# A change to a kernel

A Trainium2 kernel in raw Bass. Each change is traced through the code before it is run; then its result is given, and at the end why.

## The inputs

From the reference program:

~~~python
D_MODEL = 1024
BATCH = 1
SEQ = 512
DEPTH = 1
SSM_WIDTH = D_MODEL // 2
ATTN_WIDTH = D_MODEL - SSM_WIDTH
SSM_GROUP = 16
SSM_GROUPS = SSM_WIDTH // SSM_GROUP
SSM_STATE = 64
DT_MIN = 1e-3
DT_MAX = 1e-1
DA_HEADS = 4
DA_VDIM = ATTN_WIDTH // DA_HEADS
DA_QKDIM = DA_VDIM // 2
Q_BLOCK = 128
ROPE_THETA = 10000.0
MEM_LEN = 256
X_HEADS = 4
X_HEAD_DIM = D_MODEL // X_HEADS
N_EXPERTS = 64
TOP_K = 8
N_EXPERT_GROUPS = 8
TOPK_GROUPS = 4
D_EXPERT = D_MODEL // 4
D_SHARED = D_EXPERT
ROUTED_SCALE = 2.5
MOE_BLOCK = 128
EPS = 1e-6
kernel_name = "hybrid_s5_diffattn_moe_layer"
~~~

The reference program's inputs, by name, type and shape:

~~~text
x: float32 [1, 512, 1024]
mem: float32 [1, 256, 1024]
positions: int32 [1, 512]
g_mix: float32 [1, 1024]
w_in: float32 [1, 1024, 2048]
a_re: float32 [1, 32, 64]
a_im: float32 [1, 32, 64]
log_dt: float32 [1, 32]
b_re: float32 [1, 32, 64, 16]
b_im: float32 [1, 32, 64, 16]
c_re: float32 [1, 32, 16, 64]
c_im: float32 [1, 32, 16, 64]
d_skip: float32 [1, 512]
w_glu: float32 [1, 512, 512]
g_ssm_out: float32 [1, 512]
lam_q1: float32 [1, 64]
lam_k1: float32 [1, 64]
lam_q2: float32 [1, 64]
lam_k2: float32 [1, 64]
g_sub: float32 [1, 128]
w_out: float32 [1, 1024, 1024]
g_x: float32 [1, 1024]
g_mem: float32 [1, 1024]
wq_x: float32 [1, 1024, 1024]
wk_x: float32 [1, 1024, 1024]
wv_x: float32 [1, 1024, 1024]
wo_x: float32 [1, 1024, 1024]
g_ffn: float32 [1, 1024]
w_router: float32 [1, 1024, 64]
router_bias: float32 [1, 64]
w_gate: float32 [1, 64, 1024, 256]
w_up: float32 [1, 64, 1024, 256]
w_down: float32 [1, 64, 256, 1024]
ws_gate: float32 [1, 1024, 256]
ws_up: float32 [1, 1024, 256]
ws_down: float32 [1, 256, 1024]
g_final: float32 [1024]
~~~

## The kernel

This version passes the check below. Parts that the changes do not touch are left out, as marked.

~~~python
import math
from contextlib import ExitStack
import numpy as np
import concourse.bass as bass
from concourse import mybir
ALU = mybir.AluOpType
ACT = mybir.ActivationFunctionType
AX = mybir.AxisListType
F32 = mybir.dt.float32
I32 = mybir.dt.int32
U32 = mybir.dt.uint32
P = 128
D = 1024
S = 512
NT = S // P
# ... lines 16 to 26 left out
DE = 256
# ... lines 28 to 41 left out
C_ID, C_ONE, C_CAUSAL, C_FREQ, C_SLOT, C_BEFORE, C_FOLD, C_KEY, C_EPS = 0, 128, 192, 320, 352, 356, 420, 484, 485
# ... lines 43 to 135 left out
def hybrid_layer(nc, t, consts, out):
    ctx = ExitStack()
    def sb(name, shape, dt=F32):
        return ctx.enter_context(nc.sbuf_tensor(name, shape, dt))
    def sem(name):
        return ctx.enter_context(nc.semaphore(name))
    h = sb("h", [P, NT, D])
    tok = sb("tok", [P, NT * D])
    act_t = sb("act_t", [P, NC_D * S])
    z = sb("z", [P, NT * 2048])
    dw = sb("dw", [P, 3, 2048])
    ring = sb("ring", [P, 4, 6144])
    cst = sb("cst", [P, NCONST])
    pcol = sb("pcol", [P, NROWS])
    gcat = sb("gcat", [P, NC_D])
    st = sb("st", [P, 96])
    ti = sb("ti", [P, 8], I32)
    ps = ctx.enter_context(nc.psum_tensor("ps", [P, 8, 512], F32))
    tok3 = tok[:].rearrange("p (i d) -> p i d", i=NT)
    at3 = act_t[:].rearrange("p (c n) -> p c n", c=NC_D)
    z3 = z[:].rearrange("p (i d) -> p i d", i=NT)
    ringf = ring[:].rearrange("p a b -> p (a b)")
    ident = cst[:, C_ID:C_ID + P]
    ones = cst[:, C_ONE:C_ONE + NE]
    fold = cst[:, C_FOLD:C_FOLD + NE]
    causal = cst[:, C_CAUSAL:C_CAUSAL + P]
    def view(base, off, *dims):
        n = int(np.prod(dims))
        v = base[:, off:off + n]
        names = "abcd"[:len(dims)]
        if len(dims) == 1:
            return v
        return v.rearrange("p (%s) -> p %s" % (" ".join(names), " ".join(names)),
                           **{k: d for k, d in zip(names, dims)})
    K = 256
    bp = view(ringf, 0, 2, NPR, P)
    cab = [view(ringf, 16 * K, NPR, 2, P), view(ringf, 32 * K, NPR, 2, P)]
    toep = view(ringf, 48 * K, G, P)
    t1 = view(ringf, 64 * K, 2048)
    sx = [view(ringf, 64 * K, NPR, NCH), view(ringf, 68 * K, NPR, NCH)]
    ya = ringf[:, 72 * K:80 * K]
    small = view(ya, 0, 8, 256)
    braw, bbar = [small[:, 0, :], small[:, 1, :]], [small[:, 2, :], small[:, 3, :]]
    ccol = [small[:, 4, :], small[:, 5, :]]
    cz = [small[:, 0:2, :], small[:, 6:8, :]]
    craw = [small[:, 6, :], small[:, 7, :]]
    kvx = ringf[:, 80 * K:96 * K]
    prow = kvx[0:96, 4096 - P:4096]
    ab = [view(kvx, 0, 2048), view(kvx, 8 * K, 2048)]
    un2 = kvx[0:NCH, :]
    tr = [view(kvx, 0, NPR, NCH), view(kvx, 4 * K, NPR, NCH)]
    magt = view(kvx, 8 * K, NPR, NCH)
    tr2 = view(kvx, 12 * K, NPR, NCH)
    un = tok[0:NCH, :].rearrange("p (s d) -> p s d", s=CH)
    ut = view(act_t, 0, G, NCH)
# ... lines 191 to 196 stand in the diff
    kt = view(ringf, 8 * K, HEADS, S)
    wt = view(act_t, 0, 2, NT, P)
    gl = [view(ringf, (16 + i * 8) * K, NT, SW) for i in range(4)]
    ygt = view(ringf, 64 * K, 4, S)
    dsk = z3[:, 0, SW:2 * SW]
    mem_junk = view(ringf, 8 * K, 2, D)
    memt = view(ya, 0, NC_D, MEM)
    kx = view(kvx, 0, NC_D, MEM)
    vx = view(kvx, 8 * K, 2, D)
    qx = view(z, 0, NC_D, S)
    pt = view(z, 16 * K, 8, S)
    pcr = view(ya, 0, 2, 4, MEM)
    st2 = sb("st2", [P, 64])
    rs_x, rs_q, rs_m = st2[:, 44:48], st2[:, 48:52], st2[:, 52:56]
    csl = sb("csl", [P, max(2 * NT * DQ // 2, NLATE + NE)])
    csn = csl[:, 0:2 * NT * DQ // 2].rearrange("p (t i f) -> p t i f", t=2, i=NT)
    rsc = view(ringf, 0, 512)
    sm = sb("sm", [P, 24, 16])
    pw = sb("pw", [P, 2, 9, 16])
    pup = view(ringf, 4 * K, 2, 8, 16)
    tg = nc.dram_tensor("normed_tokens", (S, D), F32, kind="Internal").ap()
    yr = nc.dram_tensor("expert_rows", (S * TOPK, D), F32, kind="Internal").ap()
    tvd = nc.dram_tensor("slot_values", (NE, S), F32, kind="Internal").ap()
    blocks = []
    def half_blocks(name, ncb):
        w = t[name][0]
        for cb in range(ncb):
            for hf in range(2):
                src = w[hf * 512:(hf + 1) * 512, cb * 512:(cb + 1) * 512].rearrange("(c p) n -> p c n", p=P)
                blocks.append((name, cb, hf, [(lambda v: v.rearrange("p (c n) -> p c n", c=4), src)]))
    half_blocks("w_in", 4)
    blocks.append(("mem", 0, 0, [(lambda v: v.rearrange("p (m d) -> p m d", m=2),
                                  t["mem"][0].rearrange("(m p) d -> p m d", p=P))]))
    half_blocks("wk_x", 2)
    half_blocks("wv_x", 2)
    blocks.append(("w_glu", 0, 0, [(lambda v: v.rearrange("p (c n) -> p c n", c=4),
                                    t["w_glu"][0].rearrange("(c p) n -> p c n", p=P))]))
    for part, rows in enumerate((slice(SW, D), slice(0, SW))):
        for cb in range(2):
            src = t["w_out"][0][rows, cb * 512:(cb + 1) * 512].rearrange("(c p) n -> p c n", p=P)
            blocks.append(("w_out", part, cb, [(lambda v: v.rearrange("p (c n) -> p c n", c=4), src)]))
    half_blocks("wq_x", 2)
    half_blocks("wo_x", 2)
    for hf in range(2):
        blocks.append(("ws_gu", 0, hf, [
            (lambda v, j=j: v.rearrange("p (c j n) -> p c j n", c=4, j=2)[:, :, j, :],
             t[nm][0][hf * 512:(hf + 1) * 512, :].rearrange("(c p) n -> p c n", p=P))
            for j, nm in enumerate(("ws_gate", "ws_up"))]))
    blocks.append(("ws_down", 0, 0, [(lambda v: v.rearrange("p (c n) -> p c n", c=2),
                                      t["ws_down"][0].rearrange("(c p) n -> p c n", p=P))]))
    index = {b[:3]: i for i, b in enumerate(blocks)}
    dw_loaded = [sem(f"dw_loaded{i}") for i in range(3)]
    dw_target, run = [], [0, 0, 0]
    for i, b in enumerate(blocks):
# ... lines 251 to 346 left out
    s_orde = sem("row_order_by_token_evac")
# ... lines 348 to 353 left out
    s_tab = sem("slot_tables_ready")
    s_sh = sem("shared_filled")
    s_shs = sem("shared_silu_ready")
    s_shh = sem("shared_hidden_ready")
    s_sht = sem("shared_turned")
    s_she = sem("shared_turned_evac")
# ... lines 360 to 363 left out
    s_tvc = sem("slot_values_copied")
# ... lines 365 to 385 left out
    for name, cb, hf, _ in blocks:
# ... lines 387 to 405 left out
    sha = view(tok, 0, NT, DE)
    shat = view(tok, D, 2, S)
# ... lines 408 to 416 left out
    keys, above, earlier = smf[0:NE, 128:192], smf[0:NE, 192:256], smf[0:NE, 0:NE]
# ... lines 418 to 460 left out
        after = [x for x in range(NE) if LAST_ROUND[x] > r]
# ... lines 462 to 491 left out
    def _(sp):
        sp.dma_start(cst[:], consts[:, 0:NCONST]).then_inc(s_x[0], 16)
        for hf in range(2):
            cols = slice(hf * 512, (hf + 1) * 512)
            sp.dma_start(h[:, :, cols], t["x"][0].rearrange("(i p) d -> p i d", p=P)[:, :, cols]).then_inc(s_x[hf], 16)
# ... lines 497 to 558 left out
        sp.wait_ge(s_tvc, 2)
# ... lines 560 to 563 left out
        sp.wait_ge(s_tab, 1)
# ... lines 565 to 616 left out
        for i in range(NT):
            for n in range(2):
                cols = slice(n * 512, (n + 1) * 512)
                sp.wait_ge(s_fin, 2 * i + n + 1)
                sp.dma_start(out[0, i * P:(i + 1) * P, cols], h[:, i, cols]).then_inc(s_out, 16)
        sp.wait_ge(s_out, 16 * 2 * NT)
    @block.tensor
    def _(pe):
        def turn(done, n_tok, src, waits, chunks=range(NC_D)):
            for c in chunks:
                for i in range(n_tok):
                    for s, v in waits(c, i):
                        pe.wait_ge(s, v)
                    ins = pe.transpose(ps[:, c, i * P:(i + 1) * P], src[:, i, c * P:(c + 1) * P], ident)
# ... lines 631 to 661 left out
        pe.transpose(ps[:, 7, 0:NROWS], prow[0:NROWS, :], ident[0:NROWS, 0:NROWS]).then_inc(s_pc, 1)
# ... lines 663 to 669 left out
        for cb in range(4):
            if cb == 0:
                waits = []
            elif cb == 1:
                pe.wait_ge(s_par, 16 * 17)
                for ri in range(2):
                    for kk in range(2):
                        ins = pe.transpose(ps[:, 7, (ri * 2 + kk) * P:(ri * 2 + kk + 1) * P],
                                           craw[ri][:, kk * P:(kk + 1) * P], ident)
# ... lines 679 to 705 left out
        for n in range(8):
# ... lines 707 to 711 left out
            for k in range(4 * q, 4 * q + 4):
                ins = pe.transpose(ps[:, (n + 2) % 8, (k % 4) * P:(k % 4 + 1) * P], ab[ri][:, k * P:(k + 1) * P], ident)
# ... lines 714 to 716 left out
        for b in range(4):
            for c in (2 * b, 2 * b + 1):
                for m in range(2):
                    ins = pe.transpose(ps[:, 2 + b, (c % 2) * MEM + m * P:(c % 2) * MEM + (m + 1) * P],
                                       memn[:, m, c * P:(c + 1) * P], ident)
            ins.then_inc(s_mt, 1)
        pe.wait_ge(s_un2, 1)
        for g in range(G):
# ... lines 725 to 728 left out
            ins = pe.transpose(ps[:, LATE_BANKS[g // 8], (g % 8) * NCH:(g % 8 + 1) * NCH], un2[:, g * P:(g + 1) * P],
                               ident[0:NCH, 0:NCH])
# ... lines 731 to 740 left out
        for w in range(2):
            for hd in range(HEADS):
# ... lines 743 to 746 left out
                for i in range(NT):
                    ins = pe.transpose(ps[:, 2 + hd, i * P:(i + 1) * P],
                                       z3[:, i, SW * (1 + w) + hd * P:SW * (1 + w) + (hd + 1) * P], ident)
# ... lines 750 to 793 left out
        def scores(u):
# ... lines 795 to 797 left out
            for m in range(2):
                rows = slice(m * DQ, (m + 1) * DQ)
# ... lines 800 to 802 left out
        def turn_weights(u):
# ... lines 804 to 807 left out
            for j in range(i + 1):
                ins = pe.transpose(ps[:, 4 + u % 2, j * P:(j + 1) * P],
                                   z3[:, 2 * (u % 2), 2 * SW + j * P:2 * SW + (j + 1) * P], ident)
# ... lines 811 to 833 left out
        def turn_gelu(c):
# ... lines 835 to 839 left out
            for i in range(NT):
                ins = pe.transpose(ps[:, 7, i * P:(i + 1) * P], gl[0][:, i, c * P:(c + 1) * P], ident)
# ... lines 842 to 856 left out
        def turn_half(bank0, src, ready):
            for c in range(4):
                for i in range(NT):
                    if c == 0:
                        pe.wait_ge(ready, i + 1)
                    ins = pe.transpose(ps[:, bank0 + c, i * P:(i + 1) * P], src[:, i, c * P:(c + 1) * P], ident)
                ins.then_inc(s_tf, 1)
        def out_part(part, cb, bank0, bank_waits=()):
# ... lines 865 to 881 left out
        for cb in range(2):
# ... lines 883 to 893 left out
        def cross_turn(i):
            pe.wait_ge(s_w, NU + i + 1)
            for q in range(8):
                ins = pe.transpose(ps[:, 2 * i + q // 4, (q % 4) * P:(q % 4 + 1) * P],
                                   pcr[:, i % 2, q // 2, (q % 2) * P:(q % 2 + 1) * P], ident)
                if q % 4 == 3:
                    ins.then_inc(s_wtf, 1)
        def cross_out(half, heads):
            cols = slice(half * 256, (half + 1) * 256)
            pe.wait_ge(s_wte, NU + 4 * (half + 1))
            for hd in heads:
                for b in range(2):
                    for m in range(2):
                        ins = pe.matmul(ps[:, 4 * half + hd, b * 256:(b + 1) * 256],
                                        vx[:, m, hd * 256 + b * P:hd * 256 + (b + 1) * P], pt[:, 2 * hd + m, cols],
# ... lines 909 to 918 left out
        cross_turn(3)
        cross_out(0, range(2, 4))
        cross_out(1, range(4))
        for cb in range(2):
            dense([("wo_x", cb, 0), ("wo_x", cb, 1)], 4 * cb, NT, tokens_lhs, weight_rhs, s_wox,
                  bank_waits=[[(s_coea, 2), (s_coev, 2)], [], [(s_coea, 4), (s_coev, 4)], []] if cb == 0 else ())
        turn(s_tf, NT, h, lambda c, i: [(s_h2, c + 4)] if c % 4 == 0 and i == 0 else [])
        pe.wait_ge(s_tea, 16)
        pe.wait_ge(s_tev, 16)
        pe.wait_ge(s_rt, 16 * 4)
        for c in range(NC_D):
            rows = slice((c % 2) * NE, (c % 2 + 1) * NE)
            ins = pe.matmul(ps[rows, 1, :], wr[:, c, :], at3[:, c, :], start=(c < 2), stop=(c >= NC_D - 2))
        ins.then_inc(s_lg, 1)
        def logits():
            pe.wait_ge(s_sgm, 1)
            for i in range(NT):
                ins = pe.matmul(ps[:, 0, i * NE:(i + 1) * NE], half_logits[:, i * P:(i + 1) * P], fold,
                                start=True, stop=True)
            ins.then_inc(s_lg, 1)
        def slot_values():
            pe.wait_ge(s_cnt, 1)
            for i in range(NT):
                ins = pe.matmul(ps[0:NE, 0, 0:NE], ones, scr[:, 3, i * NE:(i + 1) * NE],
                                start=(i == 0), stop=(i == NT - 1))
            for i in range(NT):
                ins = pe.matmul(ps[0:NE, 0, NE:NE + 1], scr[:, 3, i * NE:(i + 1) * NE], ones[:, 0:1],
                                start=(i == 0), stop=(i == NT - 1))
            ins.then_inc(s_cntf, 1)
            pe.wait_ge(s_cnt, 2)
            for i in range(NT):
                ins = pe.transpose(ps[0:NE, 1, i * P:(i + 1) * P], scr[:, 7, i * NE:(i + 1) * NE], ident)
            ins.then_inc(s_vt, 1)
        def row_order():
            pe.wait_ge(s_cnt, 3)
            pe.matmul(ps[0:NE, 2, :], earlier, tv[0:NE, :], start=True, stop=True).then_inc(s_cntf, 1)
            for i in range(NT):
                ins = pe.matmul(ps[:, 3, i * NE:(i + 1) * NE], tv[0:NE, i * P:(i + 1) * P], earlier,
                                start=True, stop=True)
            ins.then_inc(s_ord, 1)
        def expert_ids():
            pe.wait_ge(s_cnti, 1)
            pe.matmul(ps[0:1, 0, 2 * NE:2 * NE + TO_LOW], exp_of[0:NE, 0:1], place[:, 0:TO_LOW], start=True, stop=True)
            pe.matmul(ps[0:1, 0, 2 * NE + TO_LOW:3 * NE], exp_of[0:NE, 0:1], place[:, 2 * NR + FROM_HIGH:3 * NR],
                      start=True, stop=True).then_inc(s_srf, 1)
        def tables(bank, *columns):
            for span in columns:
                for q, k, lo, hi in table_spans(span):
                    ins = pe.matmul(ps[q * QW:(q + 1) * QW, bank, lo:hi], ts_[0:NE, k * QW:(k + 1) * QW],
                                    place[:, q * NR + lo:q * NR + hi], start=True, stop=True)
            ins.then_inc(s_srf, 1)
        def low_tables():
            pe.wait_ge(s_srt, 1)
            tables(0, (FROM_HIGH, TO_LOW))
# ... lines 973 to 1001 stand in the diff
                                    start=(c == 0), stop=(c == 1))
                ins.then_inc(s_shd, 1)
        pe.wait_ge(s_srt, 2)
        tables(3, (0, FROM_HIGH), (TO_LOW, NR))
        def down(j, waits):
            for s, v in waits:
                pe.wait_ge(s, v)
            for n in range(2):
                for c in range(2):
                    ins = pe.matmul(ps[:, 5 + n, :], htt[j % 2][:, c, :], ring_wd(j)[:, c, n * 512:(n + 1) * 512],
                                    start=(c == 0), stop=(c == 1))
            ins.then_inc(e_y, 1)
        def column_tiles(r):
            kind, xs, _ = UNITS[r]
            width = {"F": P, "G": P, "H": 2 * QW, "M": 2 * QW, "T": QW, "U": QW}[kind]
            return [(slice(n * width, (n + 1) * width), xs[n * width // QW]) for n in range(P // width)]
        def round_gate_up(r):
            for x in range(NE):
                if FIRST_ROUND[x] == r:
                    pe.wait_ge(ring_gu[BUF[x]], 32 * NTH[x])
            pe.wait_ge(e_xt, r + 1)
            if r == 1:
                pe.wait_ge(s_tab, 3)
            for c in range(NC_D):
                for rows, x in column_tiles(r):
                    ins = pe.matmul(ps[rows, 2 + r % 2, :], xtt[r % 2][:, c, rows], ring_wgu(BUF[x])[:, :, c, :],
                                    start=(c == 0), stop=(c == NC_D - 1))
            ins.then_inc(e_gu, 1)
        def round_down(r):
            for x in range(NE):
                if FIRST_ROUND[x] == r:
                    pe.wait_ge(ring_dn[BUF[x]], 16 * NTH[x])
            pe.wait_ge(e_hte, r + 1)
            if r:
                pe.wait_ge(e_ye, r)
            else:
                pe.wait_ge(s_h3, 2 * NT)
            for n in range(2):
                for c in range(2):
                    for rows, x in column_tiles(r):
                        ins = pe.matmul(ps[rows, 5 + n, :], htt[r % 2][:, c, rows],
                                        ring_wd(BUF[x])[:, c, n * 512:(n + 1) * 512], start=(c == 0), stop=(c == 1))
            ins.then_inc(e_y, 1)
        def turn_hidden(r):
            pe.wait_ge(e_hid, r + 1)
            if r == 0:
                pe.wait_ge(s_h3, NT + 1)
            for c in range(2):
                ins = pe.transpose(ps[:, 4, c * P:(c + 1) * P], hid[r % 2][:, c:DE:2], ident)
            ins.then_inc(e_ht, 1)
        def expert(e, j, it, held, first=False, last=False):
            pe.wait_ge(ring_gu[j], it * 32 + 32 * (held + 1))
            pe.wait_ge(e_xt, e + 1)
            for c in range(NC_D):
# ... lines 1056 to 1058 left out
            if not last:
                pe.wait_ge(xg_ld[(j + 1) % 4], it * 16 + 16 * (NR // 4 + 1 + (j + 1) // 4))
                for c in range(NC_D):
                    ins = pe.transpose(ps[:, c // 4, (c % 4) * P:(c % 4 + 1) * P],
                                       xg[(j + 1) % 4][:, c:D:NC_D], ident)
# ... lines 1064 to 1068 left out
            for c in range(2):
                ins = pe.transpose(ps[:, 4, c * P:(c + 1) * P], hid[j % 2][:, c:DE:2], ident)
            ins.then_inc(e_ht, 1)
        def one_pass(p):
            base, itb = p * NE + NR, p * (NE // 4)
            pe.wait_ge(xg_ld[0], p * (4 * NE) + 16 * (NR // 4 + 1))
            for c in range(NC_D):
                ins = pe.transpose(ps[:, c // 4, (c % 4) * P:(c % 4 + 1) * P], xg[0][:, c:D:NC_D], ident)
# ... lines 1077 to 1085 left out
        for r in range(NR):
            round_gate_up(r)
            if r + 1 < NR:
                turn_tokens(r + 1)
# ... lines 1090 to 1093 left out
        def sum_right_halves(loads, rounds):
            for i in range(NT):
                pe.matmul(ps[:, i, :], ident, h[:, i, 512:D], start=True, stop=False)
# ... lines 1097 to 1116 left out
        with pe.Else():
            with pe.Fori(0, PASSES) as p:
                pe.wait_ge(s_srt, p + 3)
                pe.sem_inc(s_pc, 1)
                pe.transpose(ps[:, 0, 0:NE], pass_ts[0:NE, :], ident[0:NE, 0:NE]).then_inc(s_srf, 1)
                pe.wait_ge(s_tab, p + 4)
# ... lines 1123 to 1125 left out
    def _(act):
# ... lines 1127 to 1140 left out
        def turned(first, gain, n_tok, dst):
            for c in range(0, NC_D, 2):
                act.wait_ge(s_tf, first + c + 1)
                if gain is None:
                    act.activation(dst[:, c, :], ps[:, c, 0:n_tok], ACT.Copy).then_inc(s_tea, 1)
                else:
                    act.activation(dst[:, c, :], ps[:, c, 0:n_tok], ACT.Copy, scale=gain[:, c:c + 1]).then_inc(s_tea, 1)
# ... lines 1148 to 1156 left out
        link(act.activation(pcol[:], ps[:, 7, 0:NROWS], ACT.Copy))
        act.activation(gcat[:, 0:4], pcol[:, R_GSSM:R_GSSM + 4], ACT.Copy).then_inc(s_pce, 1)
        turned(0, pcol[:, R_GMIX:R_GMIX + 8], S, at3)
        squares(0, NT, h, tok3, D, [[(s_x[0], 32), (s_x[1], 16)]] + [[]] * 3)
        roots(1, slice(0, NT), slice(8, 8 + NT))
# ... lines 1162 to 1172 left out
        for i in range(NT):
# ... lines 1174 to 1176 left out
            act.activation(z3[:, i, 0:SW], ps[:, i, :], ACT.Copy, scale=rs_x[:, i:i + 1]).then_inc(s_zu, 1)
        act.wait_ge(s_pc, 2)
        for ri in range(2):
            for kk in range(2):
                act.activation(ccol[ri][:, kk * P:(kk + 1) * P], ps[:, 7, (ri * 2 + kk) * P:(ri * 2 + kk + 1) * P],
                               ACT.Copy).then_inc(s_bce, 1)
        act.wait_ge(s_zero, 2)
        for ri in range(2):
            act.wait_ge(s_ca, ri + 1)
            src = (t1, ab[1])[ri]
            for a in range(2):
                rows = slice(a * NS, (a + 1) * NS)
                for q in range(2):
                    act.activation(cab[ri][rows, 8 * q:8 * q + 8, a, :],
                                   src[rows, q * 1024:(q + 1) * 1024].rearrange("p (k n) -> p k n", k=8),
                                   ACT.Copy).then_inc(s_cab, 1)
        squares(4, 2, memn, mem_junk, D, [[(dw_loaded[I_MEM % 3], dw_target[I_MEM])], []])
        roots(2, slice(4, 6), slice(12, 14))
        for i in range(NT):
            act.wait_ge(s_z, 12 + i + 1)
            act.activation(z3[:, i, 3 * SW:4 * SW], ps[:, 4 + i, :], ACT.Copy, scale=rs_x[:, i:i + 1]).then_inc(s_zu, 1)
        act.wait_ge(s_zero, 3)
        act.wait_ge(s_k, 1)
        for q in range(4):
            act.activation(toep_parts[q][0], toep_parts[q][1], ACT.Copy).then_inc(s_ke, 1)
        for k in range(4):
            act.wait_ge(s_abt, k + 1)
            act.activation(bp[:, 0, 4 * k:4 * k + 4, :], ps[:, 2 + k, :].rearrange("p (k n) -> p k n", k=4), ACT.Copy
# ... lines 1205 to 1207 left out
        act.activation(un2[:, 0:2048].rearrange("n (g s c) -> n s g c", g=16, s=CH),
                       un.rearrange("n s (g c) -> n s g c", g=G)[:, :, 0:16, :], ACT.Copy).then_inc(s_un2, 1)
        for q in range(4):
            act.wait_ge(s_ut, q + 1)
            act.activation(ut[:, 8 * q:8 * q + 8, :], ps[:, LATE_BANKS[q], :].rearrange("p (g n) -> p g n", g=8), ACT.Copy
                           ).then_inc(s_ute, 1)
        for c in range(NC_D):
            act.wait_ge(s_mt, c // 2 + 1)
            act.activation(memt[:, c, :], ps[:, 2 + c // 2, (c % 2) * MEM:(c % 2 + 1) * MEM], ACT.Copy,
                           scale=pcol[:, R_GMEM + c:R_GMEM + c + 1]).then_inc(s_mte, 1)
        for q in range(8):
# ... lines 1219 to 1221 left out
            act.activation((qt, kt)[q // 4][:, q % 4, :], ps[:, 2 + q % 4, :], ACT.Copy,
                           scale=(DQ ** -0.5, 1.0)[q // 4]).then_inc(s_qkta, 1)
        def mem_out(n, bank):
            act.wait_ge(s_kv, n + 1)
            if n < 8:
                act.activation(kx[:, n, :], ps[:, bank, 0:MEM], ACT.Copy).then_inc(s_kve, 1)
            else:
                cb, r = divmod(n - 8, 4)
                at = cb * 512 + (r % 2) * 256
                act.activation(vx[:, r // 2, at:at + 256], ps[:, bank, 0:256], ACT.Copy).then_inc(s_kve, 1)
# ... lines 1232 to 1234 left out
        for b in range(0, 4, 2):
            act.wait_ge(s_y, b + 1)
            act.activation(un_y.rearrange("n s (k c) -> n k s c", k=NPR)[:, 4 * b:4 * b + 4],
                           ps[:, 4 + b, :].rearrange("n (k s c) -> n k s c", k=4, s=CH), ACT.Copy).then_inc(s_yea, 1)
# ... lines 1239 to 1249 left out
        def outputs(i):
# ... lines 1251 to 1256 left out
            act.activation(tok3[:, i, SW:D], ps[:, 6, :], ACT.Copy).then_inc(s_oe, 1)
        exps(0)
        for u in range(NU):
# ... lines 1260 to 1275 left out
            act.activation(wt[:, u % 2, 0:u // HEADS + 1, :],
                           ps[:, 4 + u % 2, 0:n].rearrange("p (j q) -> p j q", q=P), ACT.Copy).then_inc(s_wte, 1)
            if 0 <= u - GELU_TURN_AT < 4:
                c = u - GELU_TURN_AT
                act.wait_ge(s_ygt, c + 1)
                act.activation(ygt[:, c, :], ps[:, 7, :], ACT.Copy, scale=0.5).then_inc(s_yge, 1)
        outputs(NT - 1)
        roots(3, slice(16, 32), slice(68, 84))
# ... lines 1284 to 1287 left out
        def turned_half(first, bank0, chunk0):
            for c in range(0, 4, 2):
                act.wait_ge(s_tf, first + c + 1)
                act.activation(at3[:, chunk0 + c, :], ps[:, bank0 + c, :], ACT.Copy, scale=gcat[:, chunk0 + c:chunk0 + c + 1]
                               ).then_inc(s_tea, 1)
        turned_half(8, 0, 4)
        squares(0, NT, gl[2], gl[3], SW, [[(s_y3, i + 1)] for i in range(NT)])
        turned_half(12, 4, 0)
        roots(4, slice(0, NT), slice(8, 8 + NT))
        turned(16, pcol[:, R_GX:R_GX + 8], S, at3)
        squares(0, NT, h, tok3, D, [[(s_h1, 16)]] + [[]] * 3)
        roots(5, slice(0, NT), slice(8, 8 + NT))
        for q in range(0, 8, 2):
            act.wait_ge(s_qx, q + 1)
            act.activation(qx[:, q, :], ps[:, q, :], ACT.Copy).then_inc(s_qxea, 1)
        def cross_exps(i):
            act.wait_ge(s_mx, NU + i + 1)
            if i >= 2:
                act.wait_ge(s_wtf, NU + 2 * (i - 1))
            for hd in range(4):
                act.activation(pcr[:, i % 2, hd, :], ps[:, 2 * i + hd // 2, (hd % 2) * MEM:(hd % 2 + 1) * MEM],
                               ACT.Exp, bias=st[:, 16 + 4 * (i % 2) + hd:17 + 4 * (i % 2) + hd], scale=rs_q[:, i:i + 1],
                               accum_out=st[:, 24 + 4 * (i % 2) + hd:25 + 4 * (i % 2) + hd]).then_inc(s_e, 1)
        def cross_turned(i):
            for q in range(2):
                act.wait_ge(s_wtf, NU + 2 * i + q + 1)
                act.activation(pt[:, 4 * q:4 * q + 4, i * P:(i + 1) * P],
                               ps[:, 2 * i + q, :].rearrange("p (q n) -> p q n", q=4), ACT.Copy).then_inc(s_wte, 1)
        cross_exps(0)
        cross_exps(1)
        cross_exps(2)
        cross_turned(0)
        cross_turned(1)
        cross_exps(3)
        cross_turned(2)
        cross_turned(3)
        for n in range(0, 8, 2):
            half, hd = divmod(n, 4)
            act.wait_ge(s_co, n + 1)
            act.activation(at3[:, 2 * hd:2 * hd + 2, half * 256:(half + 1) * 256],
                           ps[:, n, :].rearrange("p (q n) -> p q n", q=2), ACT.Copy).then_inc(s_coea, 1)
        act.activation(st2[:, 60:61], st2[:, 62:63], ACT.Sqrt)
        turned(24, pcol[:, R_GFFN:R_GFFN + 8], S, at3)
        squares(0, NT, h, tok3, D, [[(s_h2, 8)]] + [[]] * 3)
        act.wait_ge(s_sq, 18)
        act.activation(st[:, 8:8 + NT], st[:, 0:NT], ACT.Sqrt, scale=1.0 / D, bias=eps).then_inc(s_sd, 1)
        act.activation(st2[:, 61:62], st2[:, 62:63], ACT.Sigmoid)
        act.wait_ge(s_dev, 2)
        act.wait_ge(s_lg, 2)
        for i in range(NT):
            act.activation(scr[:, 0, i * NE:(i + 1) * NE], ps[:, 0, i * NE:(i + 1) * NE], ACT.Sigmoid,
                           scale=rs_m[:, i:i + 1]).then_inc(s_sgm, 1)
        for i in range(NT):
            act.activation(tp[:, i, :], h[:, i, :], ACT.Copy, scale=rs_m[:, i:i + 1]).then_inc(s_tp, 1)
        act.wait_ge(s_cnt, 3)
        act.activation(tvs, ps[0:NE, 1, :], ACT.Copy).then_inc(s_tvc, 1)
        for i in range(NT):
            act.wait_ge(s_sh, i + 1)
            act.activation(sha[:, i, :], ps[:, 4 + i, 0:DE], ACT.Silu, scale=rs_m[:, i:i + 1]).then_inc(s_shs, 1)
        act.wait_ge(s_ord, 1)
        act.wait_ge(s_cnti, 1)
# ... lines 1349 to 1357 stand in the diff
            if not first:
                down_out(e - 1, (j - 1) % 4)
        def down_out(e, j):
            act.wait_ge(e_y, e + 1)
            if not (isinstance(e, int) and e < 2):
                act.wait_ge(y_out[j % 2], scattered(e, j))
            act.activation(yo[j % 2], ps[:, 5:7, :].rearrange("p a b -> p (a b)"), ACT.Copy).then_inc(e_ye, 1)
        def moe_round(r):
            act.wait_ge(e_gu, r + 1)
            act.activation(slu[r % 2], ps[:, 2 + r % 2, 0:DE], ACT.Silu).then_inc(e_si, 1)
            if r:
                down_out(r - 1, (r - 1) % 4)
        def one_pass(p):
            base = p * NE + NR
            for j in range(4):
                expert(base + j, j, first=(j == 0))
            with act.Fori(1, NE // 4 - 1) as it:
                for j in range(4):
                    expert(it * 4 + base + j, j)
            for j in range(4):
                expert(base + (NE - 4 + j), j)
            down_out(base + (NE - 1), 3)
        act.wait_ge(s_tg, 16 * (NT + 1))
        act.wait_ge(s_cnti, 1)
        for r in range(NR):
            moe_round(r)
        down_out(NR - 1, (NR - 1) % 4)
        def norm_squares():
            act.wait_ge(s_gk, NT * TOPK + 1)
            for q in range(4):
                for i in range(NT):
                    for k in range(2):
                        act.activation(gate_diagonal(q, i, k), ident, ACT.Copy, scale=gate_of(q, i, k)).then_inc(s_dg, 1)
            act.activation(st2[:, 44:45], st2[:, 0:1], ACT.Sqrt)
            act.wait_ge(s_prs, 1)
            act.activation(gf, gf_spread, ACT.Copy).then_inc(s_dg, 1)
            for i in range(NT):
                act.wait_ge(s_red, i + 1)
                act.activation(tok3[:, i, 0:512], h[:, i, 0:512], ACT.Square, accum_out=st[:, i:i + 1]).then_inc(s_sq, 1)
                act.wait_ge(s_prs, 1 + i + 1)
                act.activation(tok3[:, i, 512:D], ps[:, i, :], ACT.Square, accum_out=st[:, 4 + i:5 + i]).then_inc(s_sq, 1)
                if i % 2:
                    roots(6 + i // 2, slice(i - 1, i + 1), slice(8 + i - 1, 8 + i + 1))
        with act.If(slots_needed(act) < 1):
            norm_squares()
        with act.Else():
            with act.Fori(0, PASSES) as p:
                one_pass(p)
            norm_squares()
    @block.vector
    def _(dve):
        steps, chain = [0], [s_dve]
        def link(ins):
            steps[0] += 1
# ... lines 1412 to 1520 left out
        for ri in range(2):
            for a in range(2):
                rows = slice(a * NS, (a + 1) * NS)
# ... lines 1524 to 1716 left out
        for cb in range(2):
# ... lines 1718 to 1832 left out
        dve.wait_ge(s_tvc, 1)
        sub(tvs, tvs, ps[0:NE, 2, :]).then_inc(s_tvc, 1)
        dve.wait_ge(s_tvc, 2)
        def shared_hidden(i):
            dve.wait_ge(s_shs, i + 1)
            dve.scalar_tensor_tensor(out=sha[:, i, :], in0=ps[:, 4 + i, DE:2 * DE], scalar=rs_m[:, i:i + 1],
                                     in1=sha[:, i, :], op0=ALU.mult, op1=ALU.mult).then_inc(s_shh, 1)
        def slot_table(link, tv, ts_, values, between={}):
            for q in range(SLOTS // 8):
                k, row = divmod(q, 4)
                eight = ts_[0:NE, k * QW + row:(k + 1) * QW:4]
                filled = eight if q % 2 == 0 else ts_[0:NE, k * QW + row + QW - 4:k * QW + row - 1:-4]
                left = tv[0:NE, :] if q else values
                link(dve.max(out=filled, in_=left))
                if between and q == 0:
                    dve.wait_ge(s_ord, 1)
                if between and q == SLOTS // 16 - 1:
                    dve.sem_inc(s_srt, 1)
                ins = dve.match_replace(out=tv[0:NE, :], in_to_replace=eight,
                                        in_values=left, imm_value=0.0)
                if q < SLOTS // 8 - 1:
                    link(ins)
                    for step in between.get(q, ()):
                        step()
            ins.then_inc(s_srt, 1)
        def addresses(link, row_of, bank, *columns):
            for lo, hi in columns:
                ins = dve.tensor_scalar(row_of[:, lo:hi], ps[:, bank, lo:hi], -1.0, float(S * TOPK), ALU.mult, ALU.add)
            link(ins)
            for lo, hi in columns:
                ins = dve.tensor_copy(tabs[:, 1, lo:hi], row_of[:, lo:hi])
            link(ins)
            for lo, hi in columns:
                ins = dve.tensor_scalar(tabs[:, 0, lo:hi], tabs[:, 1, lo:hi], 3, None, ALU.logical_shift_right)
            ins.then_inc(s_tab, 1)
        def expert_numbers():
            dve.wait_ge(s_srf, 1)
            dve.tensor_copy(eid[:], ps[0:1, 0, 2 * NE:3 * NE]).then_inc(s_tab, 1)
        def low_addresses():
            dve.wait_ge(s_srf, 2)
            addresses(link, row_of, 0, (FROM_HIGH, TO_LOW))
        def shared_out(n):
            cb, i = divmod(n, NT)
            hh = h[:, i, cb * 512:(cb + 1) * 512]
            dve.wait_ge(s_shd, n + 1)
            add(hh, hh, ps[:, 4 + i, :]).then_inc(s_h3, 1)
        def turned_slots(r):
            dve.wait_ge(e_xtr, r + 1)
            mul(xtt[r % 2], ps[:, 0:2, :].rearrange("p a (c n) -> p (a c) n", c=4), gain[:].unsqueeze(2).to_broadcast([P, NC_D, P])
                ).then_inc(e_xt, 1)
        def first_slots():
            dve.wait_ge(s_tg, 16 * (NT + 1))
            turned_slots(0)
        part = lambda step, n: lambda: step(n)
        slot_table(link, tv, ts_, tvs, between={
            2: [expert_numbers], 4: [part(shared_hidden, 0)], 6: [part(shared_hidden, 1)],
# ... lines 1889 to 1897 stand in the diff
            dve.wait_ge(e_xtr, e + 1)
            mul(xtt[j % 2], ps[:, 0:2, :].rearrange("p a (c n) -> p (a c) n", c=4), gain[:].unsqueeze(2).to_broadcast([P, NC_D, P])
                ).then_inc(e_xt, 1)
        def expert(e, j, last=False):
            dve.wait_ge(e_si, e + 1)
            mul(hid[j % 2], slu[j % 2], ps[:, 2 + j % 2, DE:2 * DE]).then_inc(e_hid, 1)
            if not last:
                slots_out(e + 1, (j + 1) % 4)
            dve.wait_ge(e_ht, e + 1)
            dve.tensor_copy(htt[j % 2], ps[:, 4, 0:DE].rearrange("p (c n) -> p c n", c=2)).then_inc(e_hte, 1)
        def round_gates(r):
            if r == 0:
                dve.wait_ge(s_orde, 1)
                link(dve.reciprocal(st2[:, 4:8], st2[:, 0:NT]))
            if r < NT * TOPK:
                i, k = divmod(r, TOPK)
                if r:
                    dve.wait_ge(s_gk, r)
                link(dve.scalar_tensor_tensor(out=chosen, in0=order[i], scalar=float(k), in1=gates3[:, i, :],
                                              op0=ALU.is_equal, op1=ALU.mult))
                dve.tensor_reduce(row_gate[:, r:r + 1], chosen, AX.X, ALU.add).then_inc(s_gk, 1)
            elif r == NT * TOPK:
                dve.wait_ge(s_gk, NT * TOPK)
                g3 = row_gate.rearrange("p (i k) -> p i k", i=NT)
                link(dve.tensor_scalar(row_gate, row_gate, 2.5, None, ALU.mult))
                mul(g3, g3, st2[:, 4:8].unsqueeze(2).to_broadcast([P, NT, TOPK])).then_inc(s_gk, 1)
        def moe_round(r):
            dve.wait_ge(e_si, r + 1)
            mul(hid[r % 2], slu[r % 2], ps[:, 2 + r % 2, DE:2 * DE]).then_inc(e_hid, 1)
            if r + 1 < NR:
                turned_slots(r + 1)
                round_gates(r + 1)
            dve.wait_ge(e_ht, r + 1)
            dve.tensor_copy(htt[r % 2], ps[:, 4, 0:DE].rearrange("p (c n) -> p c n", c=2)).then_inc(e_hte, 1)
        LINKS = 2 * (2 * (SLOTS // 8) - 1 + 2)
        def pass_table(p):
            before, n = steps[0], [0]
            def link_in_pass(ins):
                n[0] += 2
                ins.then_inc(s_dve, 1)
                dve.wait_ge(s_dve, p * LINKS + (before + n[0] - 1))
                dve.sem_inc(s_dve, 1)
            slot_table(link_in_pass, pass_tv, pass_ts, pass_tv[0:NE, :])
            dve.wait_ge(s_srf, p + 4)
            dve.wait_ge(s_idx, p * (2 * NE) + 2 * NR)
            addresses(link_in_pass, pass_row_of, 0, (0, NE))
            assert n[0] == LINKS
        def one_pass(p):
            base = p * NE + NR
            slots_out(base, 0)
            for j in range(4):
                expert(base + j, j)
            with dve.Fori(1, NE // 4 - 1) as it:
                for j in range(4):
# ... lines 1952 to 1954 left out
        def add_rows(q, i, loads, cols):
            n = LOADED[q][i]
            dve.wait_ge(s_yl[n], 16 * OF_LOAD[n] * (loads if q < 2 else 1))
            for k in range(2):
                link(dve.scalar_tensor_tensor(out=h[:, i, cols], in0=row_pair(q, i)[:, k, cols], scalar=gate_of(q, i, k),
                                              in1=h[:, i, cols], op0=ALU.mult, op1=ALU.add))
# ... lines 1961 to 1966 left out
        def scale(i):
            dve.wait_ge(s_dg, 2 * NT * 4 + 1)
            for n in range(2):
                cols = slice(n * 512, (n + 1) * 512)
                dve.scalar_tensor_tensor(out=h[:, i, cols], in0=ps[:, i, :] if n else h[:, i, cols], scalar=st2[:, i:i + 1],
                                         in1=gf[:, cols], op0=ALU.mult, op1=ALU.mult).then_inc(s_fin, 1)
# ... lines 1973 to 1980 left out
        def sum_and_finish(loads):
            dve.wait_ge(s_gk, NT * TOPK + 1)
            for q in range(3):
                for i in range(NT):
                    add_rows(q, i, loads, slice(0, 512))
# ... lines 1986 to 2016 left out
    def _(pool):
# ... lines 2018 to 2023 left out
                             else tabs[:, which, bass.ds(col, 1)]).then_inc(s_pool, 1)
            pool.wait_ge(s_pool, n)
            pool.sem_inc(s_idx, 1)
        def gather(j, col, n):
            index_of(j, 0, col, n)
            pool.indirect_dma_start(xg[j], None, tg, bass.IndirectOffsetOnAxis(ap=ixb[:, j:j + 1], axis=0),
                                    bounds_check=last_token, oob_is_err=False).then_inc(xg_ld[j], 16)
        def expert(e, j, col, tail=False):
            if not tail:
                pool.wait_ge(e_xtr, e + 1)
                pool.sem_inc(s_zero, 1)
                gather(j, col + 4, e * 2 + 5)
            pool.wait_ge(e_ye, e + 1)
            pool.sem_inc(s_zero, 1)
            index_of(4 + j % 2, 1, col, e * 2 + (5 - j if tail else 6))
            pool.indirect_dma_start(yr, bass.IndirectOffsetOnAxis(ap=ixb[:, 4 + j % 2:5 + j % 2], axis=0), yo[j % 2],
                                    None, bounds_check=last_row, oob_is_err=False).then_inc(y_out[j % 2], 16)
        def round_index(b, which, r, n):
            index_of(b, which, COL[r], n)
        used = [0]
        def round_gather(r):
            used[0] += 1
            round_index(r % 4, 0, r, used[0])
            pool.indirect_dma_start(xg[r % 4], None, tg, bass.IndirectOffsetOnAxis(ap=ixb[:, r % 4:r % 4 + 1], axis=0),
                                    bounds_check=last_token, oob_is_err=False).then_inc(xg_ld[r % 4], 16)
        def round_scatter(r):
            pool.wait_ge(e_ye, r + 1)
            used[0] += 1
            b = 4 + r % 2
            round_index(b, 1, r, used[0])
            pool.indirect_dma_start(yr, bass.IndirectOffsetOnAxis(ap=ixb[:, b:b + 1], axis=0), yo[r % 2],
                                    None, bounds_check=last_row, oob_is_err=False).then_inc(y_out[r % 2], 16)
        def all_scattered(n):
            for b in range(2):
                pool.wait_ge(y_out[b], n * 8)
        def one_pass(p):
            base = p * NE + NR
            pool.wait_ge(e_xtr, base)
            pool.sem_inc(s_zero, 1)
            for b in range(4):
                gather(b, b, base * 2 + (1 + b))
            for j in range(4):
                expert(base + j, j, j)
            with pool.Fori(1, NE // 4 - 1) as it:
                for j in range(4):
                    expert(it * 4 + base + j, j, it * 4 + j)
            for j in range(4):
                expert(base + (NE - 4 + j), j, NE - 4 + j, tail=True)
            all_scattered(base + NE)
        pool.wait_ge(s_sh, 4)
        pool.wait_ge(s_sq, 18)
        pool.memset(xg[0], 0.0).then_inc(s_zero, 1)
        pool.wait_ge(s_tg, 16 * (NT + 1))
        pool.wait_ge(s_shh, 1)
        pool.memset(xg[1], 0.0).then_inc(s_zero, 1)
# ... lines 2079 to 2085 stand in the diff
        pool.wait_ge(s_tab, 3)
        round_gather(1)
        pool.wait_ge(s_shd, 8)
        pool.memset(xg[3], 0.0).then_inc(s_zero, 1)
        pool.wait_ge(s_zero, 7)
        round_gather(3)
        for r in range(NR):
            if r + 4 < NR:
                pool.wait_ge(e_xtr, r + 1)
                round_gather(r + 4)
            round_scatter(r)
        pool.wait_ge(s_cnti, 1)
        with needs_passes(pool):
            all_scattered(NR)
            with pool.Fori(0, PASSES) as p:
                pool.wait_ge(s_tab, p + 4)
                pool.sem_inc(s_zero, 1)
                one_pass(p)
            pool.sem_inc(s_rows, 1)
    ctx.close()
def kernel(**inputs):
    import concourse.bacc as bacc
    from concourse.bass_utils import run_bass_kernel_spmd
    nc = bacc.Bacc("TRN2", target_bir_lowering=False, num_devices=1)
    arrays, tensors = {}, {}
    for name in INPUTS:
        a = np.ascontiguousarray(inputs[name])
        arrays[f"in_{name}"] = a
        tensors[name] = nc.dram_tensor(f"in_{name}", a.shape, mybir.dt.from_np(a.dtype), kind="ExternalInput").ap()
    arrays["in_consts"] = shape_constants()
    consts = nc.dram_tensor("in_consts", (P, NCONST + NLATE), F32, kind="ExternalInput").ap()
    out = nc.dram_tensor("out_0", (1, S, D), F32, kind="ExternalOutput").ap()
    hybrid_layer(nc, tensors, consts, out)
    r = run_bass_kernel_spmd(nc, [arrays], core_ids=[0])
    return r.results[0]["out_0"]
~~~

## The check

Each version is built for the chip and then run in the instruction-level simulator with its race detector on. The run must end, and the outputs must be finite and agree with the reference within bounds. A version can fail by a data race, a semaphore race, a deadlock, NaN or inf, wrong values, a read of memory that it has not written, or a refusal by the build. The simulator fills memory that was never written with NaN and refuses most reads of bytes that still belong to an earlier tile.

## Change 1, to the kernel above

~~~diff
--- before.py
+++ after.py
@@ -191,6 +191,7 @@
     rot = [view(act_t, 8 * K, NPR, NCH), view(act_t, 12 * K, NPR, NCH)]
     angles = [view(ringf, 8 * K, NPR, NCH), view(ringf, 12 * K, NPR, NCH)]
     LATE_BANKS = (6, 7, 0, 1)
+    SHARED_BANKS = (2, 3, 1, 2)
     un_y = tok[:, 0:2048].rearrange("p (s d) -> p s d", s=CH)
     y3 = view(ringf, 48 * K, NT, SW)
     qt = view(ringf, 0, HEADS, S)
@@ -973,29 +974,31 @@
         dense([("ws_gu", 0, 0), ("ws_gu", 0, 1)], 4, NT, tokens_lhs, weight_rhs, s_sh,
               inserted={(0, 0, 1): logits, (0, 3, 0): slot_values, (0, 3, 2): row_order, (1, 0, 0): expert_ids,
                         (1, 3, 2): low_tables})
-        pe.wait_ge(s_shh, NT)
-        for c in range(2):
-            if c == 1:
-                pe.wait_ge(s_orde, 1)
-            for i in range(NT):
-                ins = pe.transpose(ps[:, 2 + c, i * P:(i + 1) * P], sha[:, i, c * P:(c + 1) * P], ident)
+        pe.wait_ge(s_orde, 1)
+        for i in range(NT):
+            pe.wait_ge(s_shh, i + 1)
+            if i == NT - 1:
+                pe.wait_ge(s_she, 1)
+            for c in range(2):
+                ins = pe.transpose(ps[:, SHARED_BANKS[i], c * P:(c + 1) * P], sha[:, i, c * P:(c + 1) * P], ident)
             ins.then_inc(s_sht, 1)
         def turn_tokens(r):
             pe.wait_ge(xg_ld[r % 4], 16 * (r // 4 + 1))
             for c in range(NC_D):
                 ins = pe.transpose(ps[:, c // 4, (c % 4) * P:(c % 4 + 1) * P], xg[r % 4][:, c:D:NC_D], ident)
             ins.then_inc(e_xtr, 1)
-        pe.wait_ge(s_she, 2)
         i_dn = index[("ws_down", 0, 0)]
         pe.wait_ge(dw_loaded[i_dn % 3], dw_target[i_dn])
         for cb in range(2):
-            if cb == 1:
-                pe.wait_ge(s_tab, 2)
-                pe.wait_ge(s_tvc, 2)
-                turn_tokens(0)
             for i in range(NT):
-                if cb == 1:
+                if cb == 0:
+                    pe.wait_ge(s_she, i + 1)
+                else:
                     pe.wait_ge(s_h3, i + 1)
+                if cb == 1 and i == NT - 1:
+                    pe.wait_ge(s_tab, 2)
+                    pe.wait_ge(s_tvc, 2)
+                    turn_tokens(0)
                 for c in range(2):
                     ins = pe.matmul(ps[:, 4 + i, :], shat[:, c, i * P:(i + 1) * P],
                                     dw[:, i_dn % 3, c * D + cb * 512:c * D + (cb + 1) * 512],
@@ -1349,9 +1352,10 @@
         for i in range(NT):
             ins = act.activation(order[i], ps[:, 3, i * NE:(i + 1) * NE], ACT.Copy)
         ins.then_inc(s_orde, 1)
-        for c in range(2):
-            act.wait_ge(s_sht, c + 1)
-            act.activation(shat[:, c, :], ps[:, 2 + c, :], ACT.Copy).then_inc(s_she, 1)
+        for i in range(NT):
+            act.wait_ge(s_sht, i + 1)
+            act.activation(shat[:, :, i * P:(i + 1) * P],
+                           ps[:, SHARED_BANKS[i], 0:2 * P].rearrange("p (c n) -> p c n", c=2), ACT.Copy).then_inc(s_she, 1)
         def expert(e, j, first=False):
             act.wait_ge(e_gu, e + 1)
             act.activation(slu[j % 2], ps[:, 2 + j % 2, 0:DE], ACT.Silu).then_inc(e_si, 1)
@@ -1889,9 +1893,10 @@
             8: [part(shared_hidden, 2), low_addresses], 9: [part(shared_hidden, 3)],
             11: [lambda: dve.wait_ge(s_tp, NT), part(shared_out, 0)], 12: [part(shared_out, 1)], 13: [part(shared_out, 2)],
             14: [part(shared_out, 3)]})
+        for n in range(NT, 2 * NT - 1):
+            shared_out(n)
         first_slots()
-        for n in range(NT, 2 * NT):
-            shared_out(n)
+        shared_out(2 * NT - 1)
         dve.wait_ge(s_srf, 3)
         addresses(link, row_of, 3, (0, FROM_HIGH), (TO_LOW, NR))
         def slots_out(e, j):
@@ -2079,7 +2084,7 @@
         pool.wait_ge(s_zero, 5)
         pool.wait_ge(s_tab, 2)
         round_gather(0)
-        pool.wait_ge(s_sht, 2)
+        pool.wait_ge(s_sht, NT)
         pool.memset(xg[2], 0.0).then_inc(s_zero, 1)
         pool.wait_ge(s_zero, 6)
         round_gather(2)
~~~

### Trace

1. The diff, in order.
 - Adds `SHARED_BANKS = (2, 3, 1, 2)`: PSUM banks for four per-token-tile turns of `sha`.
 - PE: two transpose groups, one per column half in banks 2 and 3, become four, one per token tile. Waits touch `s_orde`, `s_shh`, `s_she`; `s_sht` now reaches 4. `s_shh, NT` goes.
 - PE: `s_she, 2` becomes `s_she, i + 1` in the first half of the down product; `turn_tokens(0)` moves to just before the last tile of the second half.
 - ACT: two copies into `shat` become four, each `[P, 2, 128]`; `s_she` now reaches 4.
 - DVE: `shared_out(4..6)` move before `first_slots()`; `shared_out(7)` stays after.
 - Pool: the wait before `memset(xg[2])` becomes `s_sht, NT`.

2. Shapes. `sha` is `[P, 4, 256]`, so `c * P:(c + 1) * P` for c = 0, 1 stays inside. Each transpose fills 128 columns of a bank, and the pair fills 0:256. ACT reads exactly `0:2 * P`, viewed as `[P, 2, 128]`, and writes `shat[:, :, i * P:(i + 1) * P]`, also `[P, 2, 128]`. Element (c, n) is channel c*128+partition of token i*128+n, the layout that `shat[:, c, i * P:(i + 1) * P]` had. `sha` holds tok columns 0..1023 and `shat` 1024..2047, so they do not overlap. An fp32 ACT read of PSUM and write to SBUF is legal, and all later dims are element steps within a partition, as the Trainium skill's SBUF page requires. Closed.

3. Bank 2 at i = 0. It held `ps[0:NE, 2, :]` from `row_order`, read by DVE in `sub(tvs, tvs, ps[0:NE, 2, :]).then_inc(s_tvc, 1)`. Can the transpose arrive before that read ends? PE waits `s_shh` 1, incremented by `shared_hidden(0)` at table step 4, and DVE had passed `dve.wait_ge(s_tvc, 2)` before the table. The read is finished.

4. Bank 3 at i = 1. It held the row-order matmuls, read by the four ACT copies into `order`; the last raises `s_orde`. PE now waits `s_orde` 1 before the first transpose. ACT is strict FIFO by the skill, and the increment is on the last copy. Closed.

5. Bank 1 at i = 2 is the new choice. It held the `slot_values` transposes, read by `act.activation(tvs, ps[0:NE, 1, :], ACT.Copy).then_inc(s_tvc, 1)`. DVE waited `s_tvc` 1 before its `sub`, and `s_shh` 3 comes after. The older logits in bank 1 precede `slot_values`. On the far side, `turn_tokens(0)` writes banks 0 and 1; PE has by then passed `s_she` 4 in the cb = 0 loop, so the ACT read for i = 2 (the third increment) is over. Closed.

6. Bank 2 again at i = 3. The first tile's ACT read must end first: `if i == NT - 1: pe.wait_ge(s_she, 1)`. ACT raises `s_she` to 1 after copying tile 0. While PE writes banks 3 and 1, ACT may read bank 2 or 3, but bank 3 is written before its `s_sht` 2 and bank 1 is a different bank. The PSUM page forbids two engines in one bank and quadrant; no pair does that. No accumulation group is open in these banks when the transposes run, so cleared bits spoil no sum.

7. Banks 4 to 7 in the first half. Bank 4+i was read by ACT's Silu and by `shared_hidden(i)`. For i = 0 the down matmul waits `s_she` 1, but PE, in program order, has already passed `s_shh` 4. All those reads are done. `shat` tile i is written before `s_she` i+1. Could ACT's later strided writes meet PE's reads of an earlier tile? Tile i+1 columns are disjoint from tile i columns in both halves of `shat`; the passing code's `pt` uses the same kind of strided tile writes, and here the byte sets are truly disjoint. Closed.

8. Does the earlier `shat` write hit something live? It may now happen after table step 4 rather than step 9. DVE work between the steps uses `tv`, `ts_`, `ps`, `sha`, `rs_m`, `row_of`, `tabs`. The tables stay in use past step 9, when the old code already wrote `shat`, so they cannot lie under it. The definitions at 408 to 416 are left out; no printed line places a reader on those bytes.

9. Second half and the DVE order, run by hand. PE cb = 0 raises `s_shd` to 1..4; DVE `shared_out(0..3)` at steps 11 to 14 raise `s_h3` to 1..4.
 - cb = 1, i = 0: waits `s_h3` 1, writes bank 4, `s_shd` 5. DVE `shared_out(4)` waits 5.
 - i = 1, 2: `s_shd` 6 and 7, matched by `shared_out(5)` and `(6)`.
 - i = 3: waits `s_h3` 4, `s_tab` 2, `s_tvc` 2, then `turn_tokens(0)` raises `e_xtr` to 1, then the matmul raises `s_shd` to 8.
 - DVE: `first_slots()` waits `e_xtr` 1, then `shared_out(7)` waits `s_shd` 8.
 PE does not wait on `e_xt` before 8. The orders agree; no cycle.

10. Do the feeders of `turn_tokens(0)` complete? It needs `xg_ld[0]` 16, from `round_gather(0)`, which waits `s_zero` 5 and `s_tab` 2. The `xg[1]` memset waits `s_shh` 1 and `s_tg`; `s_tab` 2 comes from `low_addresses` at step 8, fed by `low_tables` inside the dense product. `low_tables` needs `s_srt` 1, raised at step 7 with SLOTS of 128, behind only `shared_hidden(0)` and `(1)`, whose products precede the insertion at (1, 3, 2). None waits on the moved work. The Pool's `s_sht, NT` comes after that gather and PE raises it unaided by `xg[2]`.

11. Pool and `xg[2]`. Its place is in left-out lines, but the old wait was for all turns of `sha`. With four increments, 2 would leave tiles 2 and 3 unread; `NT` covers all four, since TensorE completes transposes in order. `xg[3]` still waits `s_shd` 8, the last read of `shat`.

12. Later users. `tables(3, ...)` writes bank 3 after `s_she` 4 and `s_srt` 2. `round_gate_up(0)` writes bank 2, also after `s_she` 4, and waits `e_xt` 1. `turn_hidden(0)` uses bank 4 after `s_h3` 5, which is still `shared_out(4)`; `round_down(0)` uses banks 5 and 6 after `s_h3` 8. `turn_tokens(1)` follows `e_xt` 1, so banks 0 and 1 have been read. `tables(3)` supplies `s_srf` 3, which DVE awaits after `shared_out(7)`, as before.

13. Semaphore sources: `s_sht` and `s_shd` rise only on PE, `s_she` on ACT, `s_h3` and `s_shh` on DVE in the printed lines, each monotone with a single incrementer. `shared_out(4..6)` no longer sits behind the `s_tg` wait, but it writes only `h`; ACT's reads of `h` into `tp` ended by `dve.wait_ge(s_tp, NT)` at step 11. Closed.

14. Weighing: no fault remains. The riskiest access is the second use of bank 2 by tile 3, closed by `pe.wait_ge(s_she, 1)`; next is bank 1, closed by the `s_tvc` to `s_shh` chain and `s_she` 4 before `turn_tokens(0)`. Remaining doubt is a left-out line that counts `s_sht` or `s_she` to 2. The forecast is a pass.

Verdict before the run: it passes the check (chance of passing: 89 in 100).

### Result

The version passed the check. It also gave the right result on a Trainium2 chip.

## Why change 1 passed

A near version failed with a data race:

~~~text
PsumBankConflict: PSUM bank conflict (core 0): Activation READ(ps) and the earlier PE WRITE(ps) both use PSUM bank 2, partitions 0-31, and nothing orders them: the earlier instruction is PE instruction #1229 and engine Activation is only synchronized with PE instructions through #1226.
Prior Instruction I-3609 :  PE Matmult wait:S[shared_hidden_ready]>=3 out=[dt.float32@ps_set+1280:[[4096, 128], [1, 128]]] in=[dt.float32@cst_set:[[486, 128], [1, 128]], dt.float32@tok_set+512:[[4096, 128], [1, 128]]] start_tensor_calc=True stop_tensor_calc=True is_transpose=True tile_size=(128, 128) tile_position=(0, 0) 
[cut]
~~~

From that version to this one:

~~~diff
--- before.py
+++ after.py
@@ -192,4 +192,5 @@
     angles = [view(ringf, 8 * K, NPR, NCH), view(ringf, 12 * K, NPR, NCH)]
     LATE_BANKS = (6, 7, 0, 1)
+    SHARED_BANKS = (2, 3, 1, 2)
     un_y = tok[:, 0:2048].rearrange("p (s d) -> p s d", s=CH)
     y3 = view(ringf, 48 * K, NT, SW)
@@ -977,6 +978,8 @@
         for i in range(NT):
             pe.wait_ge(s_shh, i + 1)
+            if i == NT - 1:
+                pe.wait_ge(s_she, 1)
             for c in range(2):
-                ins = pe.transpose(ps[:, 2 + c, i * P:(i + 1) * P], sha[:, i, c * P:(c + 1) * P], ident)
+                ins = pe.transpose(ps[:, SHARED_BANKS[i], c * P:(c + 1) * P], sha[:, i, c * P:(c + 1) * P], ident)
             ins.then_inc(s_sht, 1)
         def turn_tokens(r):
@@ -1351,7 +1354,7 @@
         ins.then_inc(s_orde, 1)
         for i in range(NT):
-            cols = slice(i * P, (i + 1) * P)
             act.wait_ge(s_sht, i + 1)
-            act.activation(shat[:, :, cols], ps[:, 2:4, cols], ACT.Copy).then_inc(s_she, 1)
+            act.activation(shat[:, :, i * P:(i + 1) * P],
+                           ps[:, SHARED_BANKS[i], 0:2 * P].rearrange("p (c n) -> p c n", c=2), ACT.Copy).then_inc(s_she, 1)
         def expert(e, j, first=False):
             act.wait_ge(e_gu, e + 1)
~~~

The change makes the turn of `sha` per token tile, so PE turns one tile while ACT still copies an earlier one. The place most likely to break is PSUM bank sharing between those two engines.

The near version wrote `ps[:, 2 + c, i * P:(i + 1) * P]` and copied `ps[:, 2:4, cols]`: every tile used banks 2 and 3. Its message names an ACT read and PE's later-tile transpose in bank 2, partitions 0-31, with nothing ordering them. The printed PE instruction waits `shared_hidden_ready` >= 3 and writes at offset 1280, which is bank 2, column 256: tile i = 2, c = 0. The columns differ from an earlier tile's, but the PSUM page's rule is by bank and quadrant, not by address. The reader's tile is not printed; it is likely tile 0 or 1.

This version gives each tile one bank, `SHARED_BANKS = (2, 3, 1, 2)`, and ACT reads only that bank. The first three tiles differ. Only tile 3 returns to bank 2, and `if i == NT - 1: pe.wait_ge(s_she, 1)` makes it wait for ACT's copy of tile 0. Bank 1 is free because DVE waited on `s_tvc`, after ACT's `tvs` copy, before `s_shh` can rise. The first `s_she` comes from tile 0 alone, so the wait cannot block itself.

The trace in hindsight. Step 6 decided it, with step 5 for bank 1; the near version's message confirms the risk that step 6 closes. Step 7 says "PE, in program order, has already passed `s_shh` 4", which is correct. No conclusion is shown false, but step 10's "behind only" is too narrow: before it raises `s_srt` 1, DVE also waits `s_ord` 1 at table step 0 and, in `expert_numbers`, `s_srf` 1 at step 2. PE raises both at insertions before (1, 3, 2), so there is still no cycle. Step 8's "after table step 4" is a loose bound, because PE passes `low_tables`, and with it the `s_srt` 1 of step 7, before the first turn. Step 8 rested partly on left-out lines 408 to 416, and on where the old write stood in time; step 11 on the left-out place of `xg[2]`; step 14 left open an unseen count of `s_sht` or `s_she`. The pass settles those for the simulated run. The right result on the chip was reported separately.

To carry over. When a turn is split so that PE fills one tile while ACT copies another, check PSUM by bank and quadrant rather than by columns, and find the wait that guards each bank's second use.
